# A change to a kernel

A Trainium2 kernel in raw Bass. Each change is traced through the code before it is run; then its result is given, and at the end why.

## The inputs

From the reference program:

~~~python
D_MODEL = 1024
BATCH = 1
SEQ = 256
DEPTH = 1
CHUNK = 64
P_DIM = 256
SB_HEAD_DIM = 64
SB_WIDTH = 3 * D_MODEL // 8
SB_HEADS = SB_WIDTH // SB_HEAD_DIM
SB_QBLOCK = 128
ML_HEADS = 4
ML_WIDTH = 3 * D_MODEL // 8
ML_HEAD_DIM = ML_WIDTH // ML_HEADS
CONV_K = 4
SGU_WIDTH = D_MODEL - SB_WIDTH - ML_WIDTH
SGU_GROUPS = 4
SGU_GROUP_DIM = SGU_WIDTH // SGU_GROUPS
SGU_BLOCK = 128
IN_SPLITS = (SB_WIDTH, SB_WIDTH, SB_WIDTH, ML_WIDTH, ML_WIDTH, ML_WIDTH, ML_WIDTH, ML_HEADS, ML_HEADS, SGU_WIDTH, SGU_WIDTH)
N_IN = 3 * SB_WIDTH + 4 * ML_WIDTH + 2 * ML_HEADS + 2 * SGU_WIDTH
N_GROUPS = 4
EXPERTS_PER_GROUP = 8
N_EXPERTS = N_GROUPS * EXPERTS_PER_GROUP
TOP_K = 2
D_EXPERT = D_MODEL // 4
MOE_BLOCK = 512
EPS = 1e-6
F32 = jnp.float32
CONV_WIDTH = D_MODEL
CONV_TAPS = 31
DIFF_HEADS = 8
DIFF_HEAD_DIM = 64
DIFF_V_DIM = 2 * DIFF_HEAD_DIM
QK_WIDTH = DIFF_HEADS * 2 * DIFF_HEAD_DIM
ATTN_WIDTH = DIFF_HEADS * DIFF_V_DIM
ROPE_THETA = 500000.0
Q_BLOCK = 128
TOP_K_2 = 8
def setup_inputs(seed=0):
    out = dict(first_inputs(seed))
    for name, value in second_inputs(seed + 1).items():
        if name != "x":
            out[name + "_2"] = value
    return out
def setup_inputs(seed=0):
    import zlib
    import numpy as np
    out = dict(_drawn_inputs(seed))
    spreads = {}
    factors = {'conv_b': 3.664,
     'igate_b': 46.644,
     'sgu_ln_b': 3.869,
     'router_gb': 3.415,
     'router_eb': 2.961,
     'ple_norm_g': 2.904,
     'norm1_g_2': 2.667,
     'conv_dw_b_2': 4.176,
     'conv_ln_g_2': 3.118,
     'conv_ln_b_2': 7.364,
     'b_pw2_2': 5.397,
     'q_norm_g_2': 4.268,
     'k_norm_g_2': 5.502,
     'lambda_q1_2': 124.96,
     'lambda_k1_2': 124.312,
     'lambda_q2_2': 7.469,
     'lambda_k2_2': 4.346,
     'subln_g_2': 2.757}
    for name, (base, spread) in spreads.items():
        noise = np.random.default_rng([zlib.crc32(name.encode()), seed]).standard_normal(out[name].shape)
        drawn = base * np.exp(spread * noise) if base else spread * noise
        out[name] = __import__('jax').numpy.asarray(drawn.astype(out[name].dtype))
    for name, factor in factors.items():
        out[name] = (out[name] * factor).astype(out[name].dtype)
    return out
~~~

## The kernel

This version passes the check below. Parts that the changes do not touch are left out, as marked.

~~~python
import contextlib
import math
import numpy as np
import concourse.bass as bass
from concourse import mybir
F32 = mybir.dt.float32
I32 = mybir.dt.int32
BF16 = mybir.dt.bfloat16
F32R = mybir.dt.float32r
ALU = mybir.AluOpType
ACT = mybir.ActivationFunctionType
AX = mybir.AxisListType
P = 128
T = 256
TT = T // P
D = 1024
KC = D // P
EPS = 1e-6
RING = 6
SLOT = KC * 512
SBW, SBH, SBD = 384, 6, 64
MLW, MLH, MLD = 384, 4, 96
# ... lines 23 to 26 left out
ROT = 8
THETA = 500000.0
LAMBDA0 = 0.2
ROUTED_SCALE = 2.5
TWO_PI = 2 * math.pi
R_N1, R_YG, R_PLE, R_SGB, R_C = 0, 8, 16, 24, 28
N_ROWS = 36
OFF = 1024
# ... lines 35 to 40 stand in the diff
FIRST, APART = 1000000, 20000
class Moe:
    pass
def rounds(eng, m, ev, body):
    body(0)
    with eng.Fori(1, m.FIXED) as it:
        body(it)
    eng.wait_ge(ev(m.p + "list"), 1)
# ... lines 49 to 55 left out
def all_rounds(eng, m):
    return eng.value_load(m.lst[0:1, m.L_ALL:m.L_ALL + 1], min_val=m.FIXED, max_val=m.most)
def wait_if(eng, sem, value):
    if not isinstance(value, int) or value > 0:
        eng.wait_ge(sem, value)
def moe_sp_first(sp, m, ev, first, last):
    for e in range(first, last):
        slot = m.gu_slot(e)
        if m.before[slot]:
            sp.wait_ge(ev(m.before[slot][0]), m.before[slot][1])
        m.load_gu(sp, slot, e, ev(f"w_in{slot}"))
def moe_sp(sp, m, ev):
# ... lines 68 to 74 stand in the diff
        slot, e = m.gu_slot(at), expert(at)
# ... lines 76 to 87 stand in the diff
    for i in range(1, m.NQ):
        e = expert(PER * i + 3)
        sp.wait_ge(ev(m.p + "gu"), m.begin[i])
        m.load_gu(sp, m.gu_slot(PER * i + 3), e, ev(f"w_in{m.gu_slot(PER * i + 3)}"))
        e = expert(PER * i)
        sp.wait_ge(ev(m.p + "down"), 2 * m.begin[i])
# ... lines 94 to 99 stand in the diff
    sp.wait_ge(ev(m.p + "list"), 1)
    n = all_rounds(sp, m)
    def pair(g, gu_done):
        down_done = g * 2
        both = [sp.value_load(m.lst[0:1, bass.ds(g + (2 + j) * JOBS, 1)], min_val=0, max_val=m.E - 1) for j in range(2)]
        sp.wait_ge(ev(m.p + "gu"), gu_done)
        for j in range(2):
            slot = m.gu_slot(m.E + j)
            m.load_gu(sp, slot, both[j], ev(m.p + "more_gu"))
# ... lines 109 to 111 left out
    with sp.If(n > m.FIXED):
        pair(m.FIXED, m.begin[m.NQ - 1])
# ... lines 114 to 119 left out
def part_out(act, m, ev, part):
    for t in range(TT):
        if part:
            act.wait_ge(ev(m.p + "rest"), 2 * part - 1 + t)
        src = m.rest[t] if part else m.tokens[:, t, :]
        act.copy(m.tok3[:, part * TT + t, :].rearrange("q (k p) -> q k p", k=KC),
                 src.rearrange("q (p k) -> q k p", k=KC)).then_inc(ev(m.p + "tok3"), 1)
def moe_pool(pool, m, ev):
# ... lines 128 to 141 stand in the diff
    pool.memset(m.seg[:, 0:NQ], float(usual))
    pool.memset(m.base[:, 0:NQ], -1.0)
    pool.memset(m.lim[:, 0:NQ], 1.0)
    pool.memset(m.lim[:, NQ:], 0.0)
    pool.memset(base2[:, :, 0:1], 1.0 + 2 * (usual - 1))
    pool.memset(base2[:, :, 1:2], 1.0)
# ... lines 148 to 162 stand in the diff
            pool.wait_ge(ev(m.p + "tok3"), 2 * part + t + 1)
            src = m.rest[t] if part else m.tokens[:, t, :]
            pool.tensor_tensor(m.rest[t].rearrange("q (p k) -> q p k", k=KC), src.rearrange("q (p k) -> q p k", k=KC),
                               m.tok3[:, part * TT + t, :].rearrange("q (k p) -> q p k", k=KC), ALU.subtract)
            pool.drain().then_inc(ev(m.p + "rest"), 1)
def moe_act(act, m, ev, ps):
    def rows_out(at, r):
        act.wait_ge(ev(m.p + "T"), at)
# ... lines 171 to 173 left out
    def one(g):
        wait_if(act, ev(m.p + "hid"), g)
        act.wait_ge(ev(m.p + "gu"), g + 1)
        act.activation(m.sg, ps[:, BG, 0:256], ACT.Silu).then_inc(ev(m.p + "silu"), 1)
        rows_out(g * 2 + 3, 0)
        rows_out(g * 2 + 4, 1)
        wait_if(act, ev(m.p + "split"), g)
# ... lines 181 to 187 stand in the diff
                              m.pos[:, :, experts[j]].to_broadcast([P, TT, JOB]), ALU.is_equal)
            dve.tensor_copy(m.tgs[:, :, 1 + j:2 + j], m.gate[:, :, experts[j]])
        dve.drain()
        dve.tensor_copy(m.oneb, m.oneh)
        dve.drain().then_inc(ev(m.p + "oneh"), 1)
    def onehot(g):
        packed = dve.value_load(m.lst[0:1, bass.ds(g, 1)], min_val=0, max_val=2 ** 24 - 1)
# ... lines 195 to 221 stand in the diff
        dve.wait_ge(ev(m.p + "hT"), g + 1)
        dve.tensor_copy(m.hidT.rearrange("p a b -> p (a b)"), ps[:, BG, 0:256])
        slot_columns()
        dve.drain().then_inc(ev(m.p + "hTe"), 1)
        wait_if(dve, ev(m.p + "comb"), g)
        dve.tensor_scalar(m.S, m.iota[:, T:2 * T], m.sc[:, 0:1], None, ALU.is_equal).then_inc(ev(m.p + "S"), 1)
        dve.wait_ge(ev(m.p + "T"), g * 2 + 4)
        onehot(g + 2)
        dve.wait_ge(ev(m.p + "down"), g * 2 + 2)
        dve.tensor_scalar(m.ys[:, 512:1024], ps[:, BD + 1, :], m.sc[:, 1:2], None, ALU.mult)
        dve.drain()
        dve.wait_ge(ev(m.p + "ya"), g + 1)
        dve.tensor_copy(m.high, m.ys)
        dve.tensor_copy(m.sc, m.scn)
        dve.drain()
# ... lines 237 to 243 stand in the diff
                             start=(t == 0), stop=(t == TT - 1), skip_group_check=True)
        return last
    def pick(r):
        for c in range(4):
            f = slice((4 * r + c) * P, (4 * r + c + 1) * P)
            for part in range(3):
                for t in range(TT):
# ... lines 251 to 257 left out
                    last = pe.matmul(ps[:, ACC + 2 * t + n, :], m.S[:, t * P:(t + 1) * P],
                                     part[:, n * 512:(n + 1) * 512], start=False, stop=True,
                                     skip_group_check=True)
        last.then_inc(ev(m.p + "comb"), 1)
    pe.wait_ge(ev(m.p + "tok3"), 3 * TT)
    pe.wait_ge(ev(m.p + "oneh"), 1)
    slots().then_inc(ev(m.p + "ip"), 1)
# ... lines 265 to 270 stand in the diff
        wait_if(pe, ev(m.p + "hTe"), g)
        for name, value in gu_here:
            pe.wait_ge(ev(name), value)
        for k in range(KC):
            for j in range(PER):
                rows = slice(JOB * j, JOB * j + JOB)
                last = pe.matmul(ps[rows, BG, :], m.xsT[:, k, rows], m.gu(gu[j], k), start=(k == 0),
                                 stop=(k == KC - 1), skip_group_check=True)
        last.then_inc(ev(m.p + "gu"), 1)
        if isinstance(g, int) and g == 0:
            pe.wait_ge(ev(m.p + "jobs"), 1)
            for i in range(4):
                last = pe.transpose(ps[0:1, BD + 1, i * JOBS:(i + 1) * JOBS], m.job[0:JOBS, i:i + 1], m.ident[0:JOBS, 0:JOBS])
            last.then_inc(ev(m.p + "jobrows"), 1)
        pe.wait_ge(ev(m.p + "oneh"), g + 2)
# ... lines 286 to 300 left out
        for n in range(2):
            for k in range(2):
                for j in range(PER):
                    rows = slice(JOB * j, JOB * j + JOB)
                    last = pe.matmul(ps[rows, BD + n, :], m.hidT[:, k, rows],
                                     m.dring[:, down[j], k * D + n * 512:k * D + n * 512 + 512],
                                     start=(k == 0), stop=(k == 1), skip_group_check=True)
            last.then_inc(ev(m.p + "down"), 1)
    for i in range(m.NQ):
        ats = range(PER * i, PER * i + PER)
# ... lines 311 to 317 stand in the diff
    extra = [m.gu_slot(m.E + j) for j in range(2)]
    with pe.Fori(0, (m.most - m.FIXED) // 8) as c:
        with pe.If(total > c * 8 + m.FIXED):
            with pe.Fori(0, 8) as k:
                with pe.If(total > c * 8 + k + m.FIXED):
                    nth = c * 8 + k + 1
                    one(c * 8 + k + m.FIXED, [extra[0], extra[1]] * 2, (0, 1, 0, 1),
# ... lines 325 to 329 left out
def route_lists_pe(pe, m, ev, ps):
    pe.wait_ge(ev(m.p + "mask"), 1)
    E = m.E
    b = ps[:, BG, :]
    pe.matmul(b[:, 0:E], m.before_tri, m.mask[:, 0, :], start=True, stop=True)
    pe.matmul(b[:, E:2 * E], m.ones, m.mask[:, 0, :], start=True, stop=False)
    pe.matmul(b[:, E:2 * E], m.before_tri, m.mask[:, 1, :], start=False, stop=True)
    pe.matmul(b[:, 2 * E:3 * E], m.ones, m.mask[:, 0, :], start=True, stop=False)
    pe.matmul(b[:, 2 * E:3 * E], m.ones, m.mask[:, 1, :], start=False, stop=True)
# ... lines 339 to 358 stand in the diff
    dve.tensor_reduce(m.rank[0:E, :], m.more[0:E, :], AX.X, ALU.add)
# ... lines 360 to 374 stand in the diff
    over = m.seg[:, NQ:]
    dve.tensor_tensor(over, c[:, :, 0], c[:, :, 1], ALU.max)
    dve.drain()
    dve.scalar_tensor_tensor(over, over, 1.0 / (2 * JOB), m.under, ALU.mult, ALU.add)
    dve.drain()
    dve.tensor_scalar(over, over, ROUND_INT, None, ALU.add)
    dve.drain()
    dve.tensor_scalar(over, over, -ROUND_INT, 0.0, ALU.add, ALU.max)
    dve.drain()
    dve.tensor_tensor_scan(m.end, m.ones[:, 0:3 * NQ], m.seg, 0.0, ALU.mult, ALU.add)
    dve.drain()
    dve.tensor_copy(m.lst[0:1, m.L_ALL:m.L_ALL + 1], m.end[0:1, 3 * NQ - 1:3 * NQ])
    dve.tensor_scalar(m.past, m.end, m.pcol, None, ALU.is_le)
    dve.tensor_tensor(m.begun, m.end, m.seg, ALU.subtract)
    dve.drain()
    start, k, lim, base, full, second = (m.st[:, x:x + 1] for x in range(1, 7))
# ... lines 391 to 397 left out
    dve.tensor_tensor_reduce(out=m.junk, in0=m.begun, in1=m.lim, scale=1.0, scalar=0.0, op0=ALU.mult, op1=ALU.add,
                             accum_out=lim)
    dve.drain()
    dve.tensor_tensor_reduce(out=m.junk, in0=m.begun, in1=m.base, scale=1.0, scalar=0.0, op0=ALU.mult, op1=ALU.add,
                             accum_out=base)
    dve.tensor_tensor(m.picked[:, :, 0:NQ], m.order.rearrange("p (i j) -> p j i", j=PER),
                      m.begun[:, 0:NQ].unsqueeze(1).to_broadcast([P, PER, NQ]), ALU.mult)
    for h in (0, 2):
        dve.tensor_tensor(m.picked[:, h:h + 2, NQ:], m.order.rearrange("p (x j) -> p j x", j=2),
                          m.begun[:, NQ:].unsqueeze(1).to_broadcast([P, 2, 2 * NQ]), ALU.mult)
    dve.drain()
    dve.tensor_reduce(m.abcd, m.picked, AX.X, ALU.add)
    dve.tensor_tensor(full, lim, k, ALU.is_gt)
    dve.scalar_tensor_tensor(base, k, 2.0, base, ALU.mult, ALU.add)
    dve.drain()
    dve.tensor_tensor(m.dif, m.abcd[:, 2:4], m.abcd[:, 0:2], ALU.subtract)
    dve.tensor_scalar(base, base, 0.0, 15.0, ALU.max, ALU.min)
    dve.drain()
    dve.tensor_tensor(second, base, full, ALU.subtract)
# ... lines 417 to 424 left out
    dve.scalar_tensor_tensor(m.job[:, 1:2], second, 16.0, base, ALU.mult, ALU.add)
    dve.drain().then_inc(ev(m.p + "jobs"), 1)
def build_program(nc, A, out):
    ctx = contextlib.ExitStack()
    with ctx:
# ... lines 430 to 432 left out
        def ev(name):
            if name not in sems:
                sems[name] = nc.alloc_semaphore(name=name)
            return sems[name]
# ... lines 437 to 440 left out
        loose = dict(allow_small_or_imprecise_dtypes=True)
        ring = sb("ring", [P, RING, SLOT])
        x_tm = sb("x_tm", [P, TT, D])
        WORK = 16032
        big = sb("big", [P, TT * D + KC * T + WORK])
        hn_tm = big[:, 0:TT * D].rearrange("p (t d) -> p t d", t=TT)
# ... lines 447 to 451 left out
        group = sb("group", [P, PER])
# ... lines 453 to 471 left out
        iota = sb("iota", [P, 2 * T])
        tok = sb("tok", [P, TT])
        ones = sb("ones", [P, 192])
        zero = sb("zero", [P, P])
        tri = sb("tri", [P, P])
        ps = ctx.enter_context(nc.psum_tensor("ps", [P, 8, 512], F32))
        def carver(at=0):
            at = [at]
            def take(name, shape):
# ... lines 481 to 483 left out
                v = work[0:shape[0], at[0]:at[0] + n]
                at[0] += n
                assert at[0] <= WORK, (name, at[0])
# ... lines 487 to 508 left out
        sgw = convbuf[:, 0:512].rearrange("p (g s) -> p g s", g=SGG)
        sgwT = convbuf[:, 512:1024].rearrange("p (g s) -> p g s", g=SGG)
        lnb = convbuf[:, 1024:1536].rearrange("p (a c) -> p a c", a=2)
        spb = mb("spb", [P, 2, 3 * P])
        spt = mb("spt", [P, 2, 3 * P])
        amt = mb("amt", [P, 2, 3 * P])
        dmt = spt
        def moe_buffers(prefix, E, group_rounds, beyond):
# ... lines 517 to 522 stand in the diff
            m.most = m.FIXED + beyond
            assert len(m.R) == m.NQ and m.most + 2 <= JOBS
            m.iota, m.tok, m.tokens = iota[:], tok, hn_tm
            m.ident, m.ones, m.before_tri = ident[:], ones[:, 0:P], tri[:]
            m.pcol, m.group, m.dring = pcol[:, 0:1], group[:], dring
            gu7 = take("gu7", [P, 4096])
            m.gu_data = lambda slot: ring[:, slot, 0:4096] if slot < RING else gu7
            m.lst = take("lst", [1, JOBS * 4 + E + 1]).bitcast(I32)
            m.L_X, m.L_ALL = JOBS * 4, JOBS * 4 + E
            m.pos = take("pos", [P, TT, E])
            m.mask = take("mask", [P, TT, E])
            m.gate = take("gate", [P, TT, E])
            m.rank_at, m.tie = take("rank_at", [P, E]), take("tie", [P, E])
            m.tie_col, m.key_col, m.rank = (take(n, [P, 1]) for n in ("tie_col", "key_col", "rank"))
            m.seg, m.base, m.lim, m.end, m.past, m.begun, m.junk = (take(n, [P, 3 * m.NQ]) for n in (
                "seg", "base", "lim", "end", "past", "begun", "junk"))
            m.under = take("under", [P, 2 * m.NQ])
            m.order, m.sorted = take("order", [P, E]), take("sorted", [P, E])
            m.st = take("st", [P, 8])
            m.abcd, m.dif, m.job = take("abcd", [P, PER]), take("dif", [P, 2]), take("job", [P, 4])
            m.own = take("own", [P, PER])
            m.oneh = take("oneh", [P, TT, P])
            m.oneb = take("oneb", [P, TT, P // 2]).bitcast(BF16)
            m.tok3 = take("tok3", [P, 3 * TT, D // 2]).bitcast(BF16)
            m.tgs = take("tgs", [P, TT, 1 + PER])
            m.xsT = take("xsT", [P, KC, P])
            m.sg = take("sg", [P, 256])
            m.hid = take("hid", [P, 256])
            m.hidT = take("hidT", [P, 2, P])
            m.counts, m.numbers = m.hidT[:, 0, :], m.hidT[:, 1, :]
            m.key, m.more, m.perm = (m.sg[:, E * r:E * r + E] for r in range(3))
            m.picked = m.hid[:, 0:3 * E].rearrange("p (j i) -> p j i", j=PER)
            m.sc, m.scn = take("sc", [P, 2]), take("scn", [P, 2])
            m.S = slot_tok[:]
            m.ys = take("ys", [P, D])
            m.high, m.low = parts[:, 0, :], parts[:, 1, :]
            m.rest = [m.ys, m.xsT.rearrange("p a b -> p (a b)")]
            m.take = carver()
            return m
        m1 = moe_buffers("a_", 32, [1, 2, 1, 1, 1, 1, 1, 1], 16)
        rw = m1.take("rw", [P, KC, 36])
        rb = m1.take("rb", [P, 36])
        bc1 = m1.take("bc1", [P, D])
        gl = m1.take("gl", [P, TT, 8])
        gv = m1.take("gv", [P, TT, 8])
        gr = m1.take("gr", [P, TT, 8])
        gm = m1.take("gm", [P, TT, 4])
        el = m1.take("el", [P, TT, 32])
        er = m1.take("er", [P, TT, 32])
        v8 = m1.take("v8", [P, TT, 8])
        p_tm = m1.take("p_tm", [P, TT, 256])
        pT = m1.take("pT", [P, 2, T])
        pg = m1.take("pg", [P, TT, D])
        def load_gu1(eng, slot, e, sem):
            for j, w in enumerate((A["w_gate"], A["w_up"])):
                eng.dma_start(m1.gu_data(slot)[:, 2048 * j:2048 * j + 2048],
                              w[0][bass.ds(e, 1)].rearrange("o (p k) n -> p (o k n)", p=P)).then_inc(sem, 16)
        m1.load_gu, m1.gu_inc, m1.w_down = load_gu1, 32, A["w_down"][0]
        m1.gu = lambda slot, k: m1.gu_data(slot).rearrange("p (j k n) -> p j k n", j=2, k=KC)[:, :, k, :]
# ... lines 582 to 602 left out
        q_tm, k_tm, o_tm = kT.rearrange("p a b -> p (a b)").rearrange("p (t d) -> p t d", t=TT), hn_tm, hn_tm
        ga = uT.rearrange("p a b -> p (a b)")[:, 0:TT * D].rearrange("p (t d) -> p t d", t=TT)
        drows = kT.rearrange("p a b -> p (a b)")[0:124, 0:2 * P].rearrange("p (a b) -> p a b", a=2)
        crows = kT.rearrange("p a b -> p (a b)")[0:3 * KC, 2 * P:3 * P]
        bcu = kT.rearrange("p a b -> p (a b)").rearrange("p (a b) -> p a b", a=2)
        bcn = convT.rearrange("p a b -> p (a b)")
        bcs = qT.rearrange("p a b -> p (a b)")[:, 0:D]
        g2row = sb("g2row", [P, D])
# ... lines 611 to 617 stand in the diff
        rb2 = late("rb2", [P, 64])
        scr = late("scr", [P, TT, 64])
        cho = late("cho", [P, TT, 64])
        chm = late("chm", [P, TT, 64])
        g8 = late("g8", [P, TT, 8, 8])
        g1v = late("g1v", [P, TT, 5, 8])
        shs = late("shs", [P, 2, T])
        shT = late("shT", [P, 2, T])
        out_tm = hn_tm
        def load_gu2(eng, slot, e, sem):
            eng.dma_start(m2.gu_data(slot), A["w_exp_gu_2"][0][bass.ds(e, 1)].rearrange(
                "o (p k) n -> p (o k n)", p=P)).then_inc(sem, 16)
        m2.load_gu, m2.gu_inc, m2.w_down = load_gu2, 16, A["w_exp_down_2"][0]
        m2.gu = lambda slot, k: m2.gu_data(slot)[:, k * 512:(k + 1) * 512]
# ... lines 632 to 634 left out
        slot_total = [0] * (RING + 1)
        slot_user = [None] * (RING + 1)
# ... lines 637 to 640 left out
        def add_load(src, k, n, by, value):
            nonlocal n_loads
            slot = n_loads % RING
# ... lines 644 to 649 left out
        def add_moe(m):
            m.before = slot_user[:]
            m.gu_total, m.down_total = slot_total[:], down_total[:]
            base = n_loads % RING
            m.gu_slot = lambda at: (base + at % GU_SLOTS) % RING if at % GU_SLOTS < RING else RING
            for e in range(m.E):
                slot_total[m.gu_slot(e)] += m.gu_inc
                down_total[e % DOWN_SLOTS] += 16
            for slot in range(RING):
# ... lines 659 to 665 left out
        add_moe(m1)
# ... lines 667 to 677 left out
        L_SD = add_load(A["w_sh_down_2"][0].rearrange("(k p) n -> p k n", p=P), 2, D, "sh_d", 1)
        add_moe(m2)
# ... lines 680 to 701 left out
        def scale_rows(dve, name, gain=None, out=hn_tm):
# ... lines 703 to 718 left out
        with nc.Block() as first:
            @first.sync
            def _(sp):
# ... lines 722 to 733 left out
                rowdma(rows96[0:32, :], A["conv_w"][0].rearrange("k (j c) -> (k j) c", c=MLD))
                rowdma(rows96[32:40, :], A["conv_b"][0].rearrange("(j c) -> j c", c=MLD))
                sp.dma_start(gate_w[:], colblock(w_in, 2688, 8)).then_inc(ev("gatew_in"), 16)
                sp.dma_start(gate_b[:, 0:1], A["igate_b"].rearrange("a h -> h a")).then_inc(ev("gatew_in"), 16)
                sp.dma_start(gate_b[:, 1:2], A["fgate_b"].rearrange("a h -> h a")).then_inc(ev("gatew_in"), 16)
                for i in range(RING):
                    load(sp, i)
# ... lines 741 to 747 stand in the diff
                sp.dma_start(rw[:, :, 0:4], A["router_gw"][0].rearrange("(k p) n -> p k n", p=P)).then_inc(ev("rw_in"), 16)
# ... lines 749 to 755 stand in the diff
                sp.dma_start(bc1, A["final_g"].rearrange("(a d) -> a d", a=1).to_broadcast([P, D])).then_inc(ev("fg_in"), 16)
                for i in L_PLE + [L_PROJ]:
                    load(sp, i)
                for i in (L_A + L_QKV)[:RING]:
                    load(sp, i)
            @first.gpsimd
            def _(pool):
# ... lines 763 to 769 left out
                pool.affine_select(out=ident[:], in_=ident[:], compare_op=ALU.not_equal, fill=1.0, base=0,
                                   pattern=[[-1, P]], channel_multiplier=1)
                pool.affine_select(out=ntri[:], in_=ntri[:], compare_op=ALU.is_ge, fill=0.0, base=0,
                                   pattern=[[-1, P]], channel_multiplier=1)
                pool.affine_select(out=sel4[:], in_=sel4[:], compare_op=ALU.not_equal, fill=1.0, base=0,
                                   pattern=[[-1, MLH], [0, P]], channel_multiplier=1)
                sq = selq[:].rearrange("p (a c) -> p a c", a=4)
                pool.affine_select(out=selq[:], in_=selq[:], compare_op=ALU.not_equal, fill=1.0, base=0,
                                   pattern=[[0, P]], channel_multiplier=1)
                for j in range(1, 4):
                    pool.drain()
                    pool.affine_select(out=selq[:], in_=selq[:], compare_op=ALU.not_equal, fill=1.0, base=-32 * j,
                                       pattern=[[0, P]], channel_multiplier=1)
# ... lines 783 to 785 left out
                pool.memset(zero[:], 0.0)
                pool.iota(iota[:, 0:T], pattern=[[1, T]], base=0, channel_multiplier=0, **loose)
                pool.iota(iota[:, T:], pattern=[[1, T]], base=-OFF, channel_multiplier=0, **loose)
                pool.iota(pcol[:], pattern=[[1, 1]], base=0, channel_multiplier=1, **loose)
                pool.memset(group[:], 1.0)
                pool.drain()
                pool.affine_select(out=group[:], in_=group[:], compare_op=ALU.is_ge, fill=0.0, base=0,
                                   pattern=[[-JOB, PER]], channel_multiplier=1)
                pool.drain()
                pool.affine_select(out=group[:], in_=group[:], compare_op=ALU.is_ge, fill=0.0, base=JOB - 1,
                                   pattern=[[JOB, PER]], channel_multiplier=-1)
                pool.iota(tok[:], pattern=[[P, TT]], base=-OFF, channel_multiplier=1, **loose)
                pool.drain()
                pool.affine_select(out=tri[:], in_=ones[:, 0:P], compare_op=ALU.is_ge, fill=0.0, base=-1,
                                   pattern=[[1, P]], channel_multiplier=-1)
                pool.drain().then_inc(ev("consts"), 1)
                def keep_causal(buf, strict):
                    blk = buf.rearrange("p (a c) -> p a c", a=3)[:, 0:3:2, :]
                    pool.affine_select(out=blk, in_=blk, compare_op=ALU.is_ge, fill=0.0, base=-1 if strict else 0,
                                       pattern=[[0, 2], [1, P]], channel_multiplier=-1).then_inc(
# ... lines 806 to 820 left out
                moe_pool(pool, m1, ev)
            @first.scalar
            def _(act):
# ... lines 824 to 933 left out
                part_out(act, m1, ev, 0)
# ... lines 935 to 938 left out
                part_out(act, m1, ev, 1)
                act.wait_ge(ev("e_shift"), 1)
                act.activation(er, er, ACT.Exp).then_inc(ev("e_expd"), 1)
                part_out(act, m1, ev, 2)
                moe_act(act, m1, ev, ps)
# ... lines 944 to 954 left out
            def _(dve):
                dve.wait_ge(ev("rstd1"), 1)
                dve.memset(gT[:, 7, :], 1.0)
                for t in range(TT):
                    dve.tensor_scalar(hn_tm[:, t, :], x_tm[:, t, :], stat[:, 4 + t:5 + t], None,
# ... lines 960 to 968 left out
                def conv_taps(taps):
                    for k in taps:
                        dve.drain()
                        for j in range(2 * MLH):
# ... lines 973 to 975 left out
                            else:
                                last = dve.scalar_tensor_tensor(qkT[:, j, :], cT[:, j, k:k + T],
# ... lines 978 to 1019 left out
                sq = hn_tm[:, 0, 0:TT * SGW].rearrange("p (t g c) -> p t g c", t=TT, g=SGG)
# ... lines 1021 to 1055 left out
                yc = hn_tm[:, :, SBW + MLW:D]
# ... lines 1057 to 1062 left out
                sumsq(stat[:, 24:26], yc, hn_tm[:, :, 0:SGW], None).then_inc(ev("yc_ss"), 1)
# ... lines 1064 to 1068 left out
                ya = hn_tm[:, :, 0:SBW]
# ... lines 1070 to 1072 left out
                sumsq(stat[:, 24:26], ya, hn_tm[:, :, SBW:SBW + MLW], None).then_inc(ev("ya_ss"), 1)
# ... lines 1074 to 1078 left out
                hb = hn_tm[:, :, SBW:SBW + MLW].rearrange("p t (h d) -> p t h d", h=MLH)
# ... lines 1080 to 1094 left out
                for t in range(TT):
                    dve.tensor_tensor(scratch[:, t, 0:MLW], hn_tm[:, t, SBW:SBW + MLW], hn_tm[:, t, SBW:SBW + MLW], ALU.mult)
# ... lines 1097 to 1106 left out
                dve.tensor_tensor(hn_tm[:, :, SBW:SBW + MLW], hn_tm[:, :, SBW:SBW + MLW], ob, ALU.mult)
# ... lines 1108 to 1121 left out
                for t in range(TT):
                    dve.wait_ge(ev("router"), t + 1)
# ... lines 1124 to 1151 left out
                dve.tensor_tensor(m1.mask, er, el, ALU.not_equal)
# ... lines 1153 to 1155 left out
                dve.wait_ge(ev("g_expd"), 1)
                dve.tensor_tensor(m1.gate, er, m1.mask, ALU.mult)
                dve.drain()
                dve.tensor_reduce(stat[:, 18:20], m1.gate, AX.X, ALU.add)
                dve.drain()
                dve.tensor_tensor(stat[:, 18:20], stat[:, 18:20], stat[:, 16:18], ALU.mult)
                dve.drain()
                dve.reciprocal(stat[:, 18:20], stat[:, 18:20])
# ... lines 1164 to 1170 stand in the diff
                    for n in range(2):
                        xx = x_tm[:, t, n * 512:(n + 1) * 512]
                        dve.tensor_tensor(xx, ps[:, 2 * t + n, :], xx, ALU.add)
                dve.drain().then_inc(ev("h3_ready"), 1)
                scale_rows(dve, "rstd3")
                dve.drain().then_inc(ev("hn3_ready"), 1)
                for n in range(2):
# ... lines 1178 to 1189 left out
            def _(pe):
# ... lines 1191 to 1195 left out
                transposes(pe, hn_tm, 0, "h_T")
# ... lines 1197 to 1255 left out
                def sb_y(h):
                    pe.wait_ge(ev("sb_masked"), 2 * h + 2)
                    a = amt[:, h % 2, :]
                    o = slice(h * SBD, (h + 1) * SBD)
# ... lines 1260 to 1311 left out
                def ml_y(h):
                    a = spb[:, h % 2, :]
                    o = slice(h * (MLD + 1), (h + 1) * (MLD + 1))
# ... lines 1315 to 1325 left out
                transposes(pe, hn_tm, 4, "y_T")
# ... lines 1327 to 1335 left out
                pe.wait_ge(ev("h2_ready"), 1)
                transposes(pe, hn_tm, 4, "h2_T")
                pe.wait_ge(ev("h2T_ready"), 1)
                pe.wait_ge(ev("rw_in"), 64)
                for t in range(TT):
                    for k in range(KC):
                        last = pe.matmul(ps[:, 4 + t, 0:36], hT[:, k, t * P:(t + 1) * P], rw[:, k, :], start=(k == 0),
# ... lines 1343 to 1349 stand in the diff
                pe.wait_ge(ev("p_in"), 16)
                for c in range(2):
                    for t in range(TT):
                        last = pe.transpose(ps[:, 0, c * T + t * P:c * T + (t + 1) * P], p_tm[:, t, c * P:(c + 1) * P], ident[:])
                last.then_inc(ev("p_T"), 1)
                transposes(pe, hn_tm, 4, "h3_T")
                pe.wait_ge(ev("h3T_ready"), 1)
# ... lines 1357 to 1377 left out
        with nc.Block() as second:
            @second.sync
            def _(sp):
# ... lines 1381 to 1399 left out
                for i in (L_A + L_QKV)[RING:]:
# ... lines 1401 to 1407 left out
                    load(sp, i)
                moe_sp_first(sp, m2, ev, 0, 2)
                sp.wait_ge(ev("h5_ready"), 1)
                small(bc2[:, 0, :], vec(A["norm2_g_2"]), "n4_in")
                small(bc2[:, 1, :], vec(mod[:, 4 * D:5 * D]), "n4_in")
                small(bc2[:, 2, :], vec(mod[:, 3 * D:4 * D]), "n4_in")
                small(rw2, A["w_router_2"][0].rearrange("(k p) n -> p k n", p=P), "rw2_in")
# ... lines 1415 to 1421 stand in the diff
                        sp.wait_ge(ev("out_ready"), 2 * t + n + 1)
                        sp.dma_start(out[0].rearrange("(t p) d -> p t d", p=P)[:, t, n * 512:(n + 1) * 512],
                                     out_tm[:, t, n * 512:(n + 1) * 512]).then_inc(ev("stored"), 16)
                sp.wait_ge(ev("stored"), 64)
            @second.gpsimd
            def _(pool):
                pool.memset(uT[:, :, 0:UPAD], 0.0)
                pool.memset(cmask, 0.0)
                for j in range(ROT):
                    pool.memset(invf[:, j:j + 1], float(np.float32(THETA) ** np.float32(-j / ROT)))
                pool.drain()
                blk = cmask.rearrange("p (a c) -> p a c", a=3)[:, 0:3:2, :]
                pool.affine_select(out=blk, in_=blk, compare_op=ALU.is_ge, fill=-1e30, base=0,
                                   pattern=[[0, 2], [-1, P]], channel_multiplier=1)
                pool.drain().then_inc(ev("c2_consts"), 1)
                pool.wait_ge(ev("h6_ready"), 1)
                moe_pool(pool, m2, ev)
            @second.scalar
            def _(act):
# ... lines 1441 to 1530 left out
                part_out(act, m2, ev, 0)
# ... lines 1532 to 1534 left out
                part_out(act, m2, ev, 1)
# ... lines 1536 to 1538 left out
                part_out(act, m2, ev, 2)
                moe_act(act, m2, ev, ps)
            @second.vector
            def _(dve):
                def modulated(name, bc, sc, sh):
# ... lines 1544 to 1547 left out
                    for t in range(TT):
                        dve.tensor_tensor(hn_tm[:, t, :], hn_tm[:, t, :], sh, ALU.add)
# ... lines 1550 to 1563 left out
                C2 = float(np.float32(TWO_PI - C1))
# ... lines 1565 to 1665 left out
                for h in range(AH):
# ... lines 1667 to 1680 left out
                    for t, (a, b) in enumerate(((0, P), (P, 3 * P))):
                        p0, p1 = pbuf[:, h % 2, 0, a:b], pbuf[:, h % 2, 1, a:b]
                        last = dve.scalar_tensor_tensor(p0, p0, st2[:, j + t:j + t + 1], p1, ALU.mult, ALU.add)
# ... lines 1684 to 1703 left out
                for n in range(2):
                    for t in range(TT):
                        half = slice(n * 512, (n + 1) * 512)
# ... lines 1707 to 1714 left out
                for n in range(2):
                    for t in range(TT):
                        half = slice(n * 512, (n + 1) * 512)
# ... lines 1718 to 1759 left out
                dve.tensor_tensor(m2.mask, chm, cho, ALU.not_equal)
                dve.drain()
                dve.tensor_tensor(m2.gate, scr, m2.mask, ALU.mult)
                dve.drain()
                dve.tensor_reduce(stat[:, 18:20], m2.gate, AX.X, ALU.add)
                dve.drain()
                dve.reciprocal(stat[:, 18:20], stat[:, 18:20])
                dve.drain()
                for t in range(TT):
                    dve.tensor_scalar(m2.gate[:, t, :], m2.gate[:, t, :], stat[:, 18 + t:19 + t], ROUTED_SCALE, ALU.mult, ALU.mult)
                for k in range(2):
                    dve.wait_ge(ev("sh_silu"), k + 1)
# ... lines 1772 to 1778 stand in the diff
                for t in range(TT):
                    for n in range(2):
                        half = slice(n * 512, (n + 1) * 512)
                        dve.tensor_tensor(out_tm[:, t, half], ps[:, 2 * t + n, :], g2row[:, half], ALU.mult)
                        dve.drain()
                        dve.tensor_tensor(out_tm[:, t, half], out_tm[:, t, half], x_tm[:, t, half], ALU.add).then_inc(
                            ev("out_ready"), 1)
            @second.tensor
            def _(pe):
# ... lines 1788 to 1799 left out
                transposes(pe, hn_tm, 4, "h5_T")
# ... lines 1801 to 1895 left out
                transposes(pe, hn_tm, 4, "h6_T")
# ... lines 1897 to 1912 left out
                pe.drain().then_inc(ev("sh_d"), 1)
                route_lists_pe(pe, m2, ev, ps)
                moe_pe(pe, m2, ev, ps)
# ... lines 1916 to 1939 left out
~~~

## The check

Each version is built for the chip and then run in the instruction-level simulator with its race detector on. The run must end, and the outputs must be finite and agree with the reference within bounds. A version can fail by a data race, a semaphore race, a deadlock, NaN or inf, wrong values, a read of memory that it has not written, or a refusal by the build. The simulator fills memory that was never written with NaN and refuses most reads of bytes that still belong to an earlier tile. The race detector takes semaphore waits and drains, with what follows from them, as order. Queue order serves between TensorE's matmuls and transposes, except in the row-tile case below; on another engine it does not order a compute instruction's write after an earlier compute instruction's read, whatever the distance. It also counts as data races, when nothing orders them, two engines on one PSUM bank and 32-partition quadrant, reads included; two matmuls from different row tiles of one tiling mode into one bank and quadrant; and two Pool instructions in which different Q7 cores both read or both write the same 16 partitions, the cores being counted from each operand's start partition. A wait on an engine's compute instruction covers its earlier compute instructions. Most reads of SBUF or PSUM bytes last written under another tensor's name are refused, padding included.

## Change 1, to the kernel above

~~~diff
--- before.py
+++ after.py
@@ -35,6 +35,7 @@
 JOB = 32
 PER = 4
 JOBS = 84
+PINNED = 2 * PER
 GU_SLOTS, DOWN_SLOTS = 7, 4
 ACC, BG, BT, BD = 0, 4, 5, 6
 ROUND_INT = float(2 ** 23)
@@ -68,7 +69,7 @@
     def down(slot, e, sem):
         sp.dma_start(m.dring[:, slot, :], m.w_down[bass.ds(e, 1)].rearrange("o (p k) n -> p (o k n)", p=P)).then_inc(sem, 16)
     def expert(at):
-        if at < PER:
+        if at < PINNED:
             return at
         return sp.value_load(m.lst[0:1, m.L_X + at:m.L_X + at + 1], min_val=0, max_val=m.E - 1)
     def load_gu(at):
@@ -76,12 +77,9 @@
         m.load_gu(sp, slot, e, ev(f"w_in{slot}"))
     def load_down(at):
         down(at % DOWN_SLOTS, expert(at), ev(f"w_in_d{at % DOWN_SLOTS}"))
-    sp.wait_ge(ev(m.p + "order"), 1)
-    for at in range(PER, RING):
-        if m.before[m.gu_slot(at)]:
-            sp.wait_ge(ev(m.before[m.gu_slot(at)][0]), m.before[m.gu_slot(at)][1])
-        load_gu(at)
     sp.wait_ge(ev(m.p + "tok3"), 3 * TT)
+    sp.wait_ge(ev(m.over[0]), m.over[1])
+    sp.wait_ge(ev(m.p + "oneh"), 1)
     for at in range(PER):
         load_down(at)
     load_gu(RING)
@@ -94,6 +92,8 @@
         down(0, e, ev("w_in_d0"))
         for j in range(1, PER):
             load_down(PER * i + j)
+        if i == 1:
+            sp.wait_ge(ev(m.p + "order"), 1)
         if i + 1 < m.NQ:
             for j in range(PER, PER + 3):
                 load_gu(PER * i + j)
@@ -128,14 +128,14 @@
     E, NQ = m.E, m.NQ
     loose = dict(allow_small_or_imprecise_dtypes=True)
     at = m.rank_at.rearrange("p (i j) -> p i j", j=PER)
-    pool.iota(at[:, :, 0:2], pattern=[[2, NQ], [1, 2]], base=2, channel_multiplier=0, **loose)
-    pool.iota(at[:, :, 2:4], pattern=[[-2, NQ], [-1, 2]], base=E + 1, channel_multiplier=0, **loose)
+    pool.iota(at[:, :, 0:2], pattern=[[2, NQ], [1, 2]], base=PINNED // 2, channel_multiplier=0, **loose)
+    pool.iota(at[:, :, 2:4], pattern=[[-2, NQ], [-1, 2]], base=E - 1 + PINNED // 2, channel_multiplier=0, **loose)
     pool.iota(m.tie, pattern=[[-1, E]], base=0, channel_multiplier=0, **loose)
     pool.iota(m.tie_col, pattern=[[0, 1]], base=0, channel_multiplier=-1, **loose)
     pool.drain()
-    pool.iota(m.rank_at[:, 0:PER], pattern=[[1, PER]], base=0, channel_multiplier=0, **loose)
-    pool.iota(m.tie[:, 0:PER], pattern=[[-APART, PER]], base=FIRST, channel_multiplier=0, **loose)
-    pool.iota(m.tie_col[0:PER, :], pattern=[[0, 1]], base=FIRST, channel_multiplier=-APART, **loose)
+    pool.iota(m.rank_at[:, 0:PINNED], pattern=[[1, PINNED]], base=0, channel_multiplier=0, **loose)
+    pool.iota(m.tie[:, 0:PINNED], pattern=[[-APART, PINNED]], base=FIRST, channel_multiplier=0, **loose)
+    pool.iota(m.tie_col[0:PINNED, :], pattern=[[0, 1]], base=FIRST, channel_multiplier=-APART, **loose)
     usual = 2 if m.R.count(2) > m.R.count(1) else 1
     base2 = m.base[:, NQ:].rearrange("p (i h) -> p i h", h=2)
     under2 = m.under.rearrange("p (i h) -> p i h", h=2)
@@ -148,15 +148,16 @@
     pool.memset(under2[:, :, 0:1], 1.0 - usual - 0.25 / JOB)
     pool.memset(under2[:, :, 1:2], -0.25 / JOB)
     pool.drain()
-    for i in range(1, NQ):
+    for i in range(PINNED // PER, NQ):
         if m.R[i] != usual:
             pool.memset(m.seg[:, i:i + 1], float(m.R[i]))
             pool.memset(base2[:, i, 0:1], 1.0 + 2 * (m.R[i] - 1))
             pool.memset(under2[:, i, 0:1], 1.0 - m.R[i] - 0.25 / JOB)
-    pool.memset(m.seg[:, 0:1], float(m.R[0]))
-    pool.memset(m.lim[:, 0:1], float(m.R[0]))
-    pool.memset(base2[:, 0, :], float(m.R[0]))
-    pool.memset(under2[:, 0, :], (1 - m.R[0]) / 2 - 0.25 / JOB)
+    for i in range(PINNED // PER):
+        pool.memset(m.seg[:, i:i + 1], float(m.R[i]))
+        pool.memset(m.lim[:, i:i + 1], float(m.R[i]))
+        pool.memset(base2[:, i, :], float(m.R[i]))
+        pool.memset(under2[:, i, :], (1 - m.R[i]) / 2 - 0.25 / JOB)
     pool.drain().then_inc(ev(m.p + "ranks"), 1)
     for part in range(2):
         for t in range(TT):
@@ -181,7 +182,8 @@
         act.wait_ge(ev(m.p + "down"), g * 2 + 1)
         act.activation(m.ys[:, 0:512], ps[:, BD, :], ACT.Copy, scale=m.sc[:, 1:2]).then_inc(ev(m.p + "ya"), 1)
     rounds(act, m, ev, one)
-def moe_dve(dve, m, ev, ps):
+def moe_dve(dve, m, ev, ps, shared=None):
+    E = m.E
     def columns(experts, firsts):
         for j in range(PER):
             dve.tensor_tensor(m.oneh[:, :, JOB * j:JOB * j + JOB], firsts[j // 2].unsqueeze(1).to_broadcast([P, TT, JOB]),
@@ -195,27 +197,36 @@
         chunks = dve.value_load(m.lst[0:1, bass.ds(g + JOBS, 1)], min_val=0, max_val=255)
         columns([bass.ds((packed >> (6 * j)) & (m.E - 1), 1) for j in range(PER)],
                 [m.iota[:, bass.ds(((chunks >> (4 * h)) & 15) * JOB, JOB)] for h in range(2)])
-    def first_group(r):
-        columns([slice(j, j + 1) for j in range(PER)], [m.iota[:, JOB * r:JOB * r + JOB]] * 2)
+    def pinned(r):
+        i = max(i for i in range(m.NQ) if m.begin[i] <= r)
+        chunk = JOB * (r - m.begin[i])
+        columns([slice(PER * i + j, PER * i + j + 1) for j in range(PER)], [m.iota[:, chunk:chunk + JOB]] * 2)
     def slot_columns():
         dve.tensor_copy(m.scn[:, 0:1], ps[:, BG, 256:257])
         dve.tensor_tensor_reduce(out=m.own, in0=ps[:, BG, 257:257 + PER], in1=m.group, scale=1.0, scalar=0.0, op0=ALU.mult,
                                  op1=ALU.add, accum_out=m.scn[:, 1:2])
+    positions(dve, m, ev, ps)
     dve.tensor_copy(m.tgs[:, :, 0], m.tok[:])
-    first_group(0)
-    job_lists(dve, m, ev)
+    pinned(0)
+    ranks(dve, m, ev)
     dve.wait_ge(ev(m.p + "ip"), 1)
     slot_columns()
     dve.drain().then_inc(ev(m.p + "sc0"), 1)
     dve.tensor_copy(m.sc, m.scn)
+    if shared:
+        shared()
+    dve.wait_ge(ev(m.p + "permp"), 1)
+    dve.tensor_copy(m.order, ps[:, BD, 0:E])
+    dve.drain()
+    dve.tensor_copy(m.lst[0:1, m.L_X:m.L_X + E], m.order[0:1, :])
+    dve.tensor_copy(m.sorted, ps[:, BD, E:2 * E])
+    dve.drain().then_inc(ev(m.p + "order"), 1)
     dve.wait_ge(ev(m.p + "T"), 2)
-    if m.R[0] > 1:
-        first_group(1)
+    pinned(1)
+    job_lists(dve, m, ev)
     dve.wait_ge(ev(m.p + "jobrows"), 1)
     dve.tensor_copy(m.lst[0:1, 0:4 * JOBS], ps[0:1, BD + 1, 0:4 * JOBS])
     dve.drain().then_inc(ev(m.p + "list"), 1)
-    if m.R[0] == 1:
-        onehot(1)
     def one(g):
         dve.wait_ge(ev(m.p + "silu"), g + 1)
         dve.tensor_tensor(m.hid, m.sg, ps[:, BG, 256:512], ALU.mult).then_inc(ev(m.p + "hid"), 1)
@@ -237,7 +248,7 @@
         dve.tensor_tensor(m.low, m.ys, m.high.bitcast(F32), ALU.subtract)
         dve.drain().then_inc(ev(m.p + "split"), 1)
     rounds(dve, m, ev, one)
-def moe_pe(pe, m, ev, ps):
+def moe_pe(pe, m, ev, ps, shared=None):
     def slots():
         for t in range(TT):
             last = pe.matmul(ps[:, BG, 256:257 + PER], m.oneh[:, t, :], m.tgs[:, t, :],
@@ -265,6 +276,12 @@
     pick(0)
     pe.wait_ge(ev(m.p + "Te"), 1)
     pick(1)
+    pe.wait_ge(ev(m.p + "perm"), 1)
+    pe.matmul(ps[:, BD, 0:m.E], m.numbers[0:m.E, :], m.perm[0:m.E, :], start=True, stop=True)
+    pe.matmul(ps[:, BD, m.E:2 * m.E], m.counts[0:m.E, :], m.perm[0:m.E, :], start=True, stop=True).then_inc(
+        ev(m.p + "permp"), 1)
+    if shared:
+        shared()
     pe.wait_ge(ev(m.p + "sc0"), 1)
     def one(g, gu, down, gu_here=(), down_here=()):
         pe.wait_ge(ev(m.p + "Te"), g * 2 + 2)
@@ -311,7 +328,7 @@
         gu_here = [(f"w_in{m.gu_slot(at)}", m.gu_total[m.gu_slot(at)] + m.gu_inc * (at // GU_SLOTS + 1)) for at in ats]
         down_here = [(f"w_in_d{at % DOWN_SLOTS}", m.down_total[at % DOWN_SLOTS] + 16 * (at // DOWN_SLOTS + 1)) for at in ats]
         for r in range(m.R[i]):
-            which = (0, 1, 2, 3) if r == 0 or i == 0 else (0, 1, 0, 1)
+            which = (0, 1, 2, 3) if r == 0 or i < PINNED // PER else (0, 1, 0, 1)
             one(m.begin[i] + r, [m.gu_slot(PER * i + w) for w in which], which, () if r else gu_here, () if r else down_here)
     pe.wait_ge(ev(m.p + "list"), 1)
     total = all_rounds(pe, m)
@@ -339,20 +356,21 @@
     for t in range(TT):
         last = pe.matmul(ps[0:E, BT, 0:1], m.mask[:, t, :], m.ones[:, 0:1], start=(t == 0), stop=(t == TT - 1))
     last.then_inc(ev(m.p + "posp"), 1)
-    pe.wait_ge(ev(m.p + "perm"), 1)
-    pe.matmul(ps[:, BD, 0:E], m.numbers[0:E, :], m.perm[0:E, :], start=True, stop=True)
-    pe.matmul(ps[:, BD, E:2 * E], m.counts[0:E, :], m.perm[0:E, :], start=True, stop=True).then_inc(ev(m.p + "permp"), 1)
-def route_lists_dve(dve, m, ev, ps):
-    E, NQ = m.E, m.NQ
-    dve.drain().then_inc(ev(m.p + "mask"), 1)
+def positions(dve, m, ev, ps):
+    E = m.E
     dve.tensor_scalar(m.numbers[0:E, :], m.ones[0:E, :], m.pcol[0:E], None, ALU.mult)
     dve.wait_ge(ev(m.p + "ranks"), 1)
     dve.wait_ge(ev(m.p + "posp"), 1)
     b = ps[:, BG, :]
+    dve.scalar_tensor_tensor(m.pos, b[:, 0:2 * E].rearrange("p (t e) -> p t e", t=TT), 1.0, m.mask, ALU.add, ALU.mult)
     dve.scalar_tensor_tensor(m.key[0:E, :], b[0:E, 2 * E:3 * E], 64.0, m.tie[0:E, :], ALU.mult, ALU.add)
     dve.scalar_tensor_tensor(m.key_col[0:E, :], ps[0:E, BT, 0:1], 64.0, m.tie_col[0:E, :], ALU.mult, ALU.add)
     dve.tensor_copy(m.st[0:E, 0:1], ps[0:E, BT, 0:1])
     dve.drain()
+    dve.tensor_scalar(m.pos, m.pos, -1.0, None, ALU.add)
+    dve.drain()
+def ranks(dve, m, ev):
+    E = m.E
     dve.tensor_scalar(m.more[0:E, :], m.key[0:E, :], m.key_col[0:E, :], None, ALU.is_gt)
     dve.tensor_scalar(m.counts[0:E, :], m.ones[0:E, :], m.st[0:E, 0:1], None, ALU.mult)
     dve.drain()
@@ -360,15 +378,6 @@
     dve.drain()
     dve.tensor_scalar(m.perm[0:E, :], m.rank_at[0:E, :], m.rank[0:E, :], None, ALU.is_equal)
     dve.drain().then_inc(ev(m.p + "perm"), 1)
-    dve.scalar_tensor_tensor(m.pos, b[:, 0:2 * E].rearrange("p (t e) -> p t e", t=TT), 1.0, m.mask, ALU.add, ALU.mult)
-    dve.drain()
-    dve.tensor_scalar(m.pos, m.pos, -1.0, None, ALU.add)
-    dve.wait_ge(ev(m.p + "permp"), 1)
-    dve.tensor_copy(m.order, ps[:, BD, 0:E])
-    dve.drain()
-    dve.tensor_copy(m.lst[0:1, m.L_X:m.L_X + E], m.order[0:1, :])
-    dve.tensor_copy(m.sorted, ps[:, BD, E:2 * E])
-    dve.drain().then_inc(ev(m.p + "order"), 1)
 def job_lists(dve, m, ev):
     E, NQ = m.E, m.NQ
     c = m.sorted.rearrange("p (x h) -> p x h", h=2)
@@ -517,6 +526,7 @@
             m = Moe()
             take = carver(DOWNS)
             m.p, m.E, m.NQ = prefix, E, E // PER
+            m.over = ("sh_d", 1) if prefix == "b_" else ("router", 2)
             m.R = group_rounds
             m.begin = [sum(m.R[:i]) for i in range(m.NQ)]
             m.FIXED = sum(m.R)
@@ -611,7 +621,7 @@
         posi = sb("posi", [P, TT], I32)
         roti = sb("roti", [P, TT * 8], I32)
         invf = sb("invf", [P, 8])
-        m2 = moe_buffers("b_", 64, [2, 3] + [2] * 12 + [1] * 2, 48)
+        m2 = moe_buffers("b_", 64, [2, 2, 3] + [2] * 11 + [1] * 2, 48)
         bc2 = m2.take("bc2", [P, 3, D])
         late = carver(DOWNS)
         rw2 = late("rw2", [P, KC, 64])
@@ -741,7 +751,7 @@
                 sp.dma_start(bada[:], A["b_ada_2"][0].rearrange("(n c) -> n c", c=512)).then_inc(ev("bada_in"), 16)
                 for i in range(RING, N_MIX):
                     load(sp, i)
-                moe_sp_first(sp, m1, ev, 0, 2)
+                moe_sp_first(sp, m1, ev, 0, PER)
                 sp.wait_ge(ev("proj_all"), 1)
                 sp.wait_ge(ev("h1_ready"), 1)
                 sp.dma_start(bc1, A["norm2_g"].to_broadcast([P, D])).then_inc(ev("n2_in"), 16)
@@ -749,7 +759,7 @@
                 sp.dma_start(rw[:, :, 4:36], A["router_ew"][0].rearrange("(k p) n -> p k n", p=P)).then_inc(ev("rw_in"), 16)
                 sp.dma_start(rb[:, 0:4], A["router_gb"].to_broadcast([P, 4])).then_inc(ev("rw_in"), 16)
                 sp.dma_start(rb[:, 4:36], A["router_eb"].to_broadcast([P, 32])).then_inc(ev("rw_in"), 16)
-                moe_sp_first(sp, m1, ev, 2, PER)
+                moe_sp_first(sp, m1, ev, PER, RING)
                 moe_sp(sp, m1, ev)
                 sp.wait_ge(ev("a_acc"), 1)
                 sp.dma_start(p_tm, A["p"][0, 0].rearrange("(t p) d -> p t d", p=P)).then_inc(ev("p_in"), 16)
@@ -1164,7 +1174,7 @@
                 dve.drain()
                 for t in range(TT):
                     dve.tensor_scalar(m1.gate[:, t, :], m1.gate[:, t, :], stat[:, 18 + t:19 + t], None, ALU.mult)
-                route_lists_dve(dve, m1, ev, ps)
+                dve.drain().then_inc(ev("a_mask"), 1)
                 moe_dve(dve, m1, ev, ps)
                 dve.wait_ge(ev("a_acc"), 1)
                 for t in range(TT):
@@ -1343,7 +1353,7 @@
                                          stop=(k == KC - 1))
                     last.then_inc(ev("router"), 1)
                 for b in range(4):
-                    pe.matmul(ps[:, b, :], zero[:], hn_tm[:, 0, 0:512], start=True, stop=True)
+                    pe.matmul(ps[:, b, :], zero[:], iota[:], start=True, stop=True)
                 route_lists_pe(pe, m1, ev, ps)
                 moe_pe(pe, m1, ev, ps)
                 pe.wait_ge(ev("hn3_ready"), 1)
@@ -1415,7 +1425,7 @@
                 small(rb2, vec(A["router_bias_2"], 64), "rw2_in")
                 sp.wait_ge(ev("h6_ready"), 1)
                 sp.dma_start(g2row[:], vec(mod[:, 5 * D:6 * D])).then_inc(ev("g2_in"), 16)
-                moe_sp_first(sp, m2, ev, 2, PER)
+                moe_sp_first(sp, m2, ev, 2, RING)
                 moe_sp(sp, m2, ev)
                 for t in range(TT):
                     for n in range(2):
@@ -1772,7 +1782,7 @@
                     dve.wait_ge(ev("sh_gu"), k + 3)
                     dve.tensor_tensor(shT[:, k, :], ps[:, 6 + k, 0:T], shs[:, k, :], ALU.mult)
                 dve.drain().then_inc(ev("sh_hid"), 1)
-                route_lists_dve(dve, m2, ev, ps)
+                dve.drain().then_inc(ev("b_mask"), 1)
                 moe_dve(dve, m2, ev, ps)
                 dve.wait_ge(ev("b_acc"), 1)
                 dve.wait_ge(ev("g2_in"), 16)
~~~

### Trace

1. Hunks in order.
- `PINNED = 8` is new. `moe_sp` uses static expert numbers below 8, drops the early `order` wait, and gains waits on `m.over` and `oneh`. The `order` wait moves to i == 1.
- `moe_pool`: new bases for `rank_at`, and `PINNED` in place of `PER` for `tie` and `tie_col`; `seg`, `lim`, `base2` and `under2` are set for two pinned groups.
- `moe_dve`: positions, pinned(0), ranks, slot columns, order, pinned(1), job lists, list.
- `moe_pe`: the perm matmuls into bank 6 (BD) move behind `pick(1)`.
- `which` holds four experts for i < 2. `m.over` is new. The b_ rounds become `[2, 2, 3] + [2] * 11 + [1] * 2`.
- SP prefetches experts in other batches. The zeroing matmul streams `iota[:]`.

2. Do the rank tables stay a permutation? Lows are 4+2i and 5+2i; highs are E+3-2i and E+2-2i. For E=64, i=2 gives 8, 9, 67-4=63 and 62; i=15 gives 34, 35, 37 and 36. Ranks 8..63 are each met once, and columns 0..7 are overwritten with 0..7 after a drain. For E=32, i=7 gives 18, 19, 21, 20. The keys of the pinned run 1000000 down to 860000 plus at most 64*256 = 16384, under the step of 20000 and far above any other key. All are exact in fp32. So `order[0:8]` is 0..7, matching the static loads.

3. Do the job lists describe pinned groups? `base` is `2k - 1`, clamped at 0. With lim 2, k=0 gives chunk 0 and k=1 gives chunk 1. A pinned group of 3 rounds would give chunk 3 at k=2, but pinned groups have R 2, 2 (b_) and 1, 2 (a_). The 3 stands at i=2, which has lim 1, where k=1,2 give bases 1 and 3, the pair form. The overflow base for R=2 is 2, for R=1 it is 1: correct next chunks. Overflow under R=2 is count/64 - 0.5 - small, rounded: count 64 gives 0, count 65 gives 1. Correct. Lines 391-397 and 417-424 are left out, unchanged.

4. Round columns. b_: begin = 0, 2, 4; `pinned(1)` picks i=0, chunk 32, `iota[:, 32:64]`. a_: begin = 0, 1, 3; `pinned(1)` picks i=1, chunk 0, experts 4..7. Round 2 uses `onehot(2)` from `one(0)`, which follows the `list` drain. FIXED: b_ is 2+2+3+22+2 = 31, before 2+3+24+2 = 31; a_ stays 9. `most` is unchanged.

5. PSUM. DVE reads BG and BT in `positions`, then drains; `pinned(0)` raises `oneh` to 1. PE waits for it before `slots()` writes BG columns 256..260 and before `pick` runs. DVE reads those columns before `sc0`, and PE waits `sc0` before the gate matmuls rewrite BG. Bank 6: perm matmuls, then `permp`, then DVE reads `order` and `sorted`. The next PE write to bank 6 is `one(0)`'s down matmul, behind `pe.wait_ge(ev(m.p + "jobs"), 1)`, and `jobs` follows the DVE reads and several drains. The b_ shared expert's bank 6 and 7 reads precede `b_mask`. Closed.

6. SBUF aliases, with `job_lists` now beside `one(0)`. `perm` lies in `m.sg`, which ACT overwrites after `gu` 1; PE reached that after its perm matmuls, and MATMULs complete in program order by the Trainium skill's TensorE page. `numbers` and `counts` lie in `hidT`, rewritten by DVE only after `hT`. `picked` lies in `m.hid`; DVE reads it inside `job_lists`, drains, and only then `one(0)` writes `hid`. ACT does not write it. The printed `job_lists` lines touch no `sg`. Could PE's `slots()` in `one(0)` see half-written `oneh`? It waits `oneh >= 2`, raised by the drain in `pinned(1)`. `pinned(1)` itself waits `T >= 2`, so both picks have read `oneb`, and `ip` covers the first read of `tgs`.

7. DVE hazards with no queue order. `ranks` reads `key` and `st`, written before two drains in `positions`. `m.pos` minus 1 follows a drain and is drained before `pinned(0)`. `sc` is copied after the `sc0` drain. `order` is drained before the `lst` copy, and `sorted` is drained before `job_lists`. `job_lists` writes other `st` columns after `ranks` is drained.

8. DMA overlays. `late` and `take` both begin at DOWNS, so `gu7` covers `rw2`, `scr`, `cho`, `chm`, `shs` and `shT`. `load_gu(RING)` now waits `sh_d` 1 (PE done with `shT` and `rw2`), `oneh` 1 (DVE done with `scr` and `chm`), and `tok3` (ACT). For a_, `m1.take = carver()` puts `rw`, `el` and `er` at the start of work, where the down slots may lie. `router` 2 closes PE's reads of `rw`, `oneh` closes DVE's, and ACT's exp on `er` precedes part 2 of `tok3`. That was the suspicion with most weight, and the three waits close it.

9. SP order. Before `order` only `at` 0..7 is used: i=1 loads gu 7 and 4's down, then 5, 6, 7. The wait on `order` precedes gu 8, 9, 10. Does an expert load ahead of `proj_all` hold back `rw_in` for ever? Experts 2 and 3 wait for users of mixer slots; the exact entries are left out. `proj_all` and then `h1_ready` are waited next anyway, before `bc1` and `rw` are issued, so mixer users should not need them. For b_, expert loads to 5 may wait `sh_d`; `rw2` and `g2row` are issued before, and PE's path to `sh_d` needs nothing later from SP. Each slot's load order and totals are unchanged.

10. Can events cycle? PE: `perm` needs DVE `ranks`, which precedes DVE's wait on `ip`. DVE waits `permp`; PE gives it after both picks, whose `Te` comes from ACT. PE at `jobs` needs `T` 2 and DVE work only. DVE at `jobrows` needs PE's gate matmuls, which need `sc0` and weights issued by SP before any wait on `order`. No cycle.

11. The zeroing matmul: `iota` is [128, 512] fp32, written by Pool before `consts`; zero times finite values is zero. `a_mask` and `b_mask` are still raised once, after a drain. Each name used in `moe_dve` (`E`, `positions`, `ranks`) is defined, and `shared` is None.

12. No fault was found. The riskiest access is the down and `gu7` load over routing buffers, closed by `m.over`, `tok3` and `oneh`. What remains is the left-out slot users and job-list lines. The forecast is a pass.

Verdict before the run: it passes the check (chance of passing: 83 in 100).

### Result

The version passed the check. It also gave the right result on a Trainium2 chip.

## Why change 1 passed

A near version failed with a data race:

~~~text
RaceCondition: Single-core race (core 0)
WRITE(big) without proper synchronization with prior op READ(big) which is DVE instruction #134, but this WRITE is only synchronized with DVE instructions through #133. The current op is SDMA packets on HWDGE queue of SP (qSPDynamicHW) engines 0,1,2,3,4,5,6,7,8,9,10,11,12,13,14,15 (#56 on engine 0).
Prior Instruction I-1822 : DVE TensorTensor wait:S[g_expd]>=1 out=[dt.float32@big_set+12785:[[20128, 128], [1, 64]]] in=[dt.float32@big_set+5564:[[20128, 128], [1, 64]], dt.float32@big_set+12721:[[20128, 128], [1, 64]]] op=AluOpType.mult 
[cut]
~~~

From that version to this one:

~~~diff
--- before.py
+++ after.py
@@ -80,4 +80,5 @@
     sp.wait_ge(ev(m.p + "tok3"), 3 * TT)
     sp.wait_ge(ev(m.over[0]), m.over[1])
+    sp.wait_ge(ev(m.p + "oneh"), 1)
     for at in range(PER):
         load_down(at)
~~~

The easiest place to break was SP's `load_down`, which writes the work area of `big`. The old code waited for `order`, raised after a DVE drain that followed all routing arithmetic. The change moves that wait to `if i == 1:`, so for the first four down loads it no longer covers DVE's routing reads.

The near version kept only `tok3` and `m.over`, which is `("router", 2)` for `a_`. `tok3` covers ACT's exp on `er`, and `router` covers PE. Neither covers the DVE multiply `dve.tensor_tensor(m1.gate, er, m1.mask, ALU.mult)`.

The message's DVE #134 waits on `g_expd` and reads `big_set+5564`. The hidden-activation and work layout puts `er` there: 4096, then 288+36+1024+48+8+64 = 1468. The writer is an SP DMA. The message's `mask` offset 12721, less 64 for `pos`, 369 for `lst` and 4096 for `gu7`, puts `gu7` at 8192 to 12287. `er` lies outside it, so of the loads behind the changed wait the writer is a `load_down`, although the line that places `dring` is not printed.

The added `sp.wait_ge(ev(m.p + "oneh"), 1)` closes it. DVE raises `oneh` in `columns` through `dve.drain().then_inc(ev(m.p + "oneh"), 1)`, after the gate work and `positions`. The deciding rule, in the check text and the message, is that such a write needs a wait or drain covering the earlier read.

The trace in hindsight. The forecast was right. Step 8 decided it: it names the down loads over `er`, and says "`oneh` closes DVE's", which is exactly the near version's missing order. Recounted and holding: the rank columns in step 2, the FIXED sum of 31 and the begins in step 4, and the 64/65 overflow edge in step 3. Step 3's base rule, step 9's slot users ("mixer users should not need them") and step 8's "may lie" rested on left-out lines. The pass settles for this run that no deadlock comes from step 9 and that the job lists give right values on these inputs; the chip run agrees on values.

To carry over. When a change moves a late wait away from a DMA that reuses scratch memory, list every engine that still reads that scratch and match each with a remaining wait; a wait covering ACT and PE says nothing about DVE's later read.
